# A change to a kernel

A Trainium2 kernel in raw Bass. Each change is traced through the code before it is run; then its result is given, and at the end why.

## The inputs

From the reference program:

~~~python
D_MODEL = 1024
BATCH = 1
SEQ = 256
DEPTH = 2
DEC_BATCH = 8
DEC_SEQ = 4
PAST_LEN = 1024
PAGE_SIZE = 128
N_EVEN = (DEPTH + 1) // 2
N_ODD = DEPTH // 2
D_FF = 2816
EPS = 1e-6
H_A = 8
DH_A = 64
H_IDX = 16
D_IDX = 64
TOPK_MAX = 256
IDX_Q_BLOCK = 64
H_B = 8
DH_B = 64
R_DECAY = 64
R_AAA = 64
R_GATE = 128
D_B_IN = 3 * H_B * DH_B + R_DECAY + R_AAA + R_GATE
LNX_EPS = 64e-5
H_C = 4
DK_C = 64
DV_C = 128
ROPE_BASE = 10000.0
H_D = 4
DK_D = 64
DV_D = 128
CONV_W = 4
CHUNK = 64
D_AB_IN = 3 * H_A * DH_A + H_IDX * D_IDX + D_IDX + H_IDX + D_B_IN
D_AB_OUT = H_A * DH_A + H_B * DH_B
D_CD_IN = 2 * H_C * DK_C + 2 * H_C * DV_C + 2 * H_D * DK_D + 2 * H_D * DV_D + 2 * H_D
D_CD_OUT = H_C * DV_C + H_D * DV_D
kernel_name = 'hybrid_dsa_rwkv7_retnet_mlstm_step'
F32 = jnp.float32
~~~

The reference program's inputs, by name, type and shape:

~~~text
x_prompt: float32 [1, 256, 1024]
x_sample: float32 [8, 4, 1024]
cache_k: float32 [1, 80, 128, 8, 64]
cache_v: float32 [1, 80, 128, 8, 64]
cache_kidx: float32 [1, 80, 128, 64]
state_rwkv: float32 [1, 8, 8, 64, 64]
state_shift: float32 [1, 8, 1792]
state_ret: float32 [1, 8, 4, 64, 128]
state_mlstm_C: float32 [1, 8, 4, 128, 64]
state_mlstm_n: float32 [1, 8, 4, 64]
state_mlstm_m: float32 [1, 8, 4]
state_conv: float32 [1, 8, 3, 512]
page_table: int32 [8, 8]
norm_g: float32 [2, 6, 1024]
ffn_wg: float32 [2, 2, 1024, 2816]
ffn_wu: float32 [2, 2, 1024, 2816]
ffn_wd: float32 [2, 2, 2816, 1024]
ab_w_in: float32 [1, 1024, 4432]
ab_w_out: float32 [1, 1024, 1024]
kidx_g: float32 [1, 64]
rwkv_mu: float32 [1, 1792]
rwkv_w0: float32 [1, 512]
rwkv_w2: float32 [1, 64, 512]
rwkv_a0: float32 [1, 512]
rwkv_a2: float32 [1, 64, 512]
rwkv_g2: float32 [1, 128, 512]
rwkv_kk: float32 [1, 512]
rwkv_ka: float32 [1, 512]
rwkv_rk: float32 [1, 8, 64]
rwkv_lnx_g: float32 [1, 512]
rwkv_lnx_b: float32 [1, 512]
cd_w_in: float32 [1, 1024, 3080]
cd_w_out: float32 [1, 1024, 1024]
ret_gn: float32 [1, 4, 128]
conv_w: float32 [1, 4, 512]
conv_b: float32 [1, 512]
mlstm_if_b: float32 [1, 2, 4]
mlstm_gn: float32 [1, 4, 128]
~~~

## The kernel

This version passes the check below. Parts that the changes do not touch are left out, as marked.

~~~python
from collections import namedtuple
from contextlib import ExitStack
import numpy as np
import concourse.bass as bass
from concourse import mybir
F32 = mybir.dt.float32
I32 = mybir.dt.int32
ALU = mybir.AluOpType
ACT = mybir.ActivationFunctionType
AX_X = mybir.AxisListType.X
P = 128
D_MODEL, D_FF = 1024, 2816
KT = D_MODEL // P
FT = D_FF // P
TP = 256
NB, TS = 8, 4
NS = NB * TS
# ... lines 18 to 25 left out
class Chip:
    def __init__(self, nc, ctx, ins, outs):
        self.nc, self.ctx, self.ins, self.outs = nc, ctx, ins, outs
# ... lines 29 to 35 left out
        self.stores = 0
        sb, sem = self.sb, self.sem
# ... lines 38 to 46 left out
        self.ident = sb("ident", [P, P])
# ... lines 48 to 59 left out
        self.pair_done = sem("pair_done")
# ... lines 61 to 83 left out
    def sb(self, name, shape, dt=F32, ctx=None):
        return self.place(name, shape, dt, ctx)[0]
# ... lines 86 to 97 left out
    def sem(self, name):
        return self.ctx.enter_context(self.nc.semaphore(name))
# ... lines 100 to 142 left out
def split_pair(c, dve, first, u, i=0):
# ... lines 144 to 189 left out
class Pre:
# ... lines 191 to 201 left out
    def act_sd(self, act, bank):
        c = self.c
        act.wait_ge(c.pre_sum, self.nth + 1)
        act.activation(self.sd[:, :], bank[:, 0:NT], ACT.Sqrt, scale=1.0 / D_MODEL,
                       bias=c.eps[:, 0:1]).then_inc(c.pre_sd, 1)
# ... lines 207 to 232 left out
class Tail:
# ... lines 234 to 264 left out
    def act(self, act, bank):
# ... lines 266 to 268 left out
        act.activation(self.sd[:, :], bank[:, 0:QT], ACT.Sqrt, scale=f2 / D_MODEL,
                       bias=c.eps[:, 0:1] if f2 == 1 else c.eps[:, 1:2]).then_inc(c.post_sd, 1)
# ... lines 271 to 372 left out
def ffn_stage(c, f, pre, next_gain, prefetch):
# ... lines 374 to 378 left out
    first, first_down = c.pairs, c.downs
# ... lines 380 to 382 left out
        def sb(n, shape, dt=F32):
            return c.sb(f"{n}{f}", shape, dt, ctx=ctx)
# ... lines 385 to 458 left out
    def vector(dve):
        def scale(u, i=0):
# ... lines 461 to 537 left out
        for half in range(2):
# ... lines 539 to 549 left out
def project_dve(c, dve, z, z_done, npairs, splits, first, pre):
    def take(u, i=0):
        dve.wait_ge(c.pair_done, i * RING + (first + u + 1))
# ... lines 553 to 588 left out
        mm = pe.matmul(c.banks[7][0:n, i:i + 1], c.rstd[0:1, t0:t0 + n], c.ones[0:1, 0:1], start=True, stop=True)
    mm.then_inc(rt_sum, 1)
CH = 5
L = 64
NP_ = CH * L
HP = 4
Z_R, Z_K, Z_V, Z_WA, Z_G = 16, 20, 24, 28, 29
# ... lines 596 to 602 stand in the diff
    S = {}
    for n in ("mix_loaded", "rows_loaded", "par_loaded", "state_loaded", "shift_ready", "mixed", "lora_in", "lora_sum", "lora_out", "ld_done", "w_done",
# ... lines 605 to 608 left out
        S[n] = c.stage_sem(n + "_rk")
    mu = par[:, 0:14]
    w0, a0, kkw, ka, rk, lng, lnb, omka = (par[:, 14 + 4 * j:18 + 4 * j] for j in range(8))
    wa2 = idx.cmask[:, :, :].rearrange("p a n -> p (a n)")
    shiftT = idx.shared_cols[:, 0:14 * NB].rearrange("p (j b) -> p j b", b=NB)
    seg = c.rstd
    spare = idx.wmask[:, :, :].rearrange("p a n -> p (a n)")
    pair_cols, bmask = spare[:, 0:8 * HP].rearrange("p (h n) -> p h n", h=HP), spare[:, 8 * HP:8 * HP + NB]
    id2, amask = z[:, 31, 0:L], z[:, 31, L:3 * L].rearrange("p (a n) -> p a n", a=2)
# ... lines 618 to 634 left out
    X = spare[:, 0:MATS].rearrange("p (n l) -> p n l", l=L)
    pair_rows = spare[0:8, MATS:MATS + HP * P].rearrange("p (h n) -> p h n", h=HP)
    I0 = spare[:, MATS + HP * P:MATS + HP * P + 2 * HP * L].rearrange("p (h a n) -> p h a n", h=HP, a=2)[:, :, :, 0:NS]
    gmask = spare[:, 2048:2048 + 2 * P].rearrange("p (a n) -> p a n", a=2)
# ... lines 639 to 645 left out
    B = c.banks
    free, early = [B[2], B[3], B[4], B[7]], [B[3], B[4], B[6], B[7]]
    r, k, v = z[:, Z_R:Z_R + 4], z[:, Z_K:Z_K + 4], z[:, Z_V:Z_V + 4]
    yT = f3
    def half(q):
# ... lines 651 to 662 stand in the diff
    def zeros(pool):
        pool.wait_ge(A["kv_used"], NB + 3)
        pool.memset(AR[:, :, :, NT:NP_], 0.0).then_inc(S["zeroed"], 1)
        pool.memset(BK[:, :, 4, :, NS:L], 0.0).then_inc(S["zeroed"], 1)
        pool.wait_ge(A["kv_used"], NB + 4)
        pool.memset(U[:, :, :, :, :], 0.0).then_inc(S["zeroed"], 1)
    def restricted_keys(pool):
        pool.wait_ge(S["x_out"], N_POWERS)
        for h in range(HP):
            pool.tensor_tensor(BKb[:, h], BKt[:, 4, h].rearrange("p (a n) -> p a n", a=1).to_broadcast([P, NB, P]),
                               bmask.rearrange("p (b a) -> p b a", a=1).to_broadcast([P, NB, P]), ALU.mult).then_inc(S["ub_done"], 1)
    def sample_decays(pool):
        for h in range(HP):
# ... lines 676 to 684 stand in the diff
        def step(out_, in0, in1, op):
            nonlocal n
            if n:
                pool.wait_ge(S["mixed"], n)
            pool.tensor_tensor(out_, in0, in1, op).then_inc(S["mixed"], 1)
# ... lines 690 to 706 stand in the diff
        step(ds, ds, rates(0, 14, NS), ALU.mult)
        step(zz[:, :, TP:NT], zz[:, :, TP:NT], ds, ALU.add)
        assert n == MIXED
    def rows_load(sp):
        sp.wait_ge(A["op_sum"], 8)
        sp.dma_start(pair_rows, c.ins["pair_rows"]).then_inc(S["rows_loaded"], 16)
        sp.wait_ge(A["ms_done"], 1)
        sp.dma_start(g2, c.ins["g2"]).then_inc(S["par_loaded"], 16)
    def last_loads(sp):
# ... lines 716 to 723 stand in the diff
        c.store(sp, c.outs["rwkv_p"], ST[:, 1])
        sp.wait_ge(S["y_sum"], 5)
# ... lines 726 to 728 left out
        c.store(sp, c.outs["rwkv_s"], s0t[:, :, :, :])
    def last_tokens(dve):
        zz = z[:, 16:30]
        dve.tensor_copy(zlast[:, :, 0:1], zz[:, :, TP - 1:TP])
        dve.tensor_copy(zlast[:, :, 1:1 + NB], zz[:, :, TP + TS - 1:NT:TS]).then_inc(S["shift_ready"], 1)
    def inputs(dve, ln):
        dve.wait_ge(S["mixed"], MIXED)
# ... lines 736 to 776 left out
    def chunks(dve, ln):
# ... lines 778 to 883 left out
    def decay_inputs(act):
        act.wait_ge(S["mixed"], MIXED)
        act.activation(decay_in, decay_in, ACT.Tanh).then_inc(S["lora_in"], 1)
    def decays_out(act):
# ... lines 888 to 891 left out
    def rates_out(act):
# ... lines 893 to 897 left out
    def decays(act):
# ... lines 899 to 903 left out
        act.activation(e2, e2, ACT.Exp, scale=-1.0).then_inc(S["w_done"], 1)
    def chunks_out(act):
# ... lines 906 to 919 left out
        for c_ in range(CH):
            act.wait_ge(S["dve_grp"], 16 + c_)
            act.activation(AKV[:, c_], B[4 + (15 + c_) % 4][:, 0:256].rearrange("p (h n) -> p h n", h=HP), ACT.Copy).then_inc(S["act_out"], 1)
        n = 0
        for it in range(1, 6):
            src, dst = (it - 1) % 2, it % 2
            for g, (m0, m1) in enumerate(GROUPS[it > 1]):
# ... lines 927 to 929 left out
                act.activation(PW[dst][:, m0:m1], B[g][:, 0:w].rearrange("p (m n) -> p m n", n=L), ACT.Copy).then_inc(S["pw_out"], 1)
                if it < 5:
                    act.wait_ge(S["pwt_sum"], n)
                    act.activation(PWT[dst][:, m0:m1], B[3 + g][:, 0:w].rearrange("p (m n) -> p m n", n=L), ACT.Copy).then_inc(S["pwt_out"], 1)
        for h in range(HP):
            act.activation(e3[:, h], Gt[:, h], ACT.Copy, scale=lng[:, h:h + 1]).then_inc(S["lora_out"], 1)
        act.wait_ge(S["i0_sum"], 1)
        act.activation(I0[:, :, :, :], B[5][:, 0:256].rearrange("p (h a t) -> p h a t", h=HP, a=2), ACT.Copy).then_inc(S["i0_out"], 1)
# ... lines 938 to 942 left out
        def outputs(c_, n, bank):
            act.wait_ge(S["y_sum"], n)
            w = L if c_ < 4 else NS
            act.activation(yT[:, :, c_ * L:c_ * L + w], B[bank][:, 0:HP * w].rearrange("p (h t) -> p h t", h=HP), ACT.Copy).then_inc(S["y_out"], 1)
# ... lines 947 to 958 left out
        for k_ in range(4):
            act_mask(act, c.xhi[:, k_], ymix[:, k_]).then_inc(out.ymix_high, 1)
# ... lines 961 to 964 left out
        act.activation(rows8, B[6][0:8, 0:NT], ACT.Sqrt, scale=1.0 / 64, bias=c.eps[0:8, 3:4]).then_inc(S["root_done"], 1)
        act.wait_ge(S["var_all"], HP)
        for h in range(HP):
# ... lines 968 to 974 stand in the diff
            pe.matmul(c.banks[h][:, 0:NT], wa2[0:64, h * P:h * P + P], decay_in, start=True, stop=True).then_inc(S["lora_sum"], 1)
    def key_squares(pe):
        pe.wait_ge(S["ld_done"], 1)
        for h in range(HP):
            mm = pe.matmul(B[1][0:8, 0:NT], pair_cols[:, h], f2[:, h], start=(h == 0), stop=(h == HP - 1))
        mm.then_inc(S["kk_sum"], 1)
    def rate_products(pe):
        for h in range(HP):
            pe.matmul(early[h][:, 0:NT], wa2[64:128, h * P:h * P + P], z[64:128, Z_WA], start=True, stop=True).then_inc(S["lora_sum"], 1)
# ... lines 984 to 988 left out
    def decays_taken(pe):
        pe.wait_ge(S["lora_out"], HP)
    def rates_taken(pe):
# ... lines 992 to 998 stand in the diff
        pe.wait_ge(S["lora_out"], 3 * HP)
        pe.wait_ge(S["mixed"], MIXED)
# ... lines 1001 to 1010 left out
    def chunk_products(pe):
# ... lines 1012 to 1054 left out
        for it in range(1, 6):
            src, dst = (it - 1) % 2, it % 2
# ... lines 1057 to 1193 left out
                out.product(pe, n, k_)
        for k_ in range(4, KT):
# ... lines 1196 to 1202 stand in the diff
GROUPS = (((0, 8), (8, 16), (16, 20)), ((0, 8), (8, 16)))
N_POWERS = 1 + len(GROUPS[0]) + 4 * len(GROUPS[1])
# ... lines 1205 to 1209 left out
NPG = 8
# ... lines 1211 to 1217 stand in the diff
SCALE_A = 64 ** -0.5
class IndexKeys:
    def __init__(self, c, ctx):
        self.table = c.sb("table", [1, NB * NPG], I32, ctx=ctx)
        self.keys = c.sb("index_keys", [P, NB, PAST], ctx=ctx)
        self.table_loaded, self.landed = c.stage_sem("table_loaded"), c.stage_sem("index_keys_landed")
        self.par_loaded = c.stage_sem("par_loaded_ds")
# ... lines 1225 to 1232 left out
    def read_numbers(self, sp, c, *sequences):
        for b in sequences:
            self.numbers[b] = [sp.value_load(self.table[0:1, bass.ds(b * NPG + j, 1)], min_val=0, max_val=c.n_pool - 1) for j in range(NPG)]
def dsa_stage(c, z, vtok, ymix, ymix_lo, idx, pre, joined):
    nc = c.nc
    npairs, stream, first = 16, c.ins["w_ab"], c.pairs
# ... lines 1239 to 1242 left out
    S = {n: c.stage_sem(n + "_ds") for n in (
        "ki_sq", "ki_sum", "ki_sd", "ki_done", "wi_done", "qi_done", "qz_zero", "qz_done",
        "ip_sum", "ip_rel", "ip_acc", "is_sum", "is_rel", "is_used", "is_out",
        "tp_max", "tp_rep", "mp_done", "q_moved", "ts_max", "ms_done",
        "sp_sum", "ri_done", "nb_done", "sp_exp", "pn_done", "pt_sum", "pt_out", "op_sum", "op_out",
        "ks_sum", "ks_out", "mb_sum", "mb_done", "ss_nb", "ss_exp", "ss_norm", "st_sum", "st_out", "pv_sum", "pv_out", "kv_used")}
    kv_landed = [c.stage_sem(f"kv_landed{i}") for i in range(6)]
    S["par_loaded"] = idx.par_loaded
    with ExitStack() as ctx:
        def sb(n, shape, dt=F32):
            return c.sb(n + "_ds", shape, dt, ctx=ctx)
        table, kix = idx.table, idx.keys
        kidg, cmask, nmask, nmask32, esel, wmask, bsel = idx.kidg, idx.cmask, idx.nmask, idx.nmask32, idx.esel, idx.wmask, idx.bsel
        two_pages, rt, par = sb("two_pages", [P, 1024]), sb("rt", [P, 3]), sb("par", [P, 14 + 8 * HP])
        assert c.top <= c.below_whi
        c.top = c.below_whi
        eight_pages = sb("eight_pages", [P, NPG, 512])
        shared = sb("shared", [P, 160 + 1536 + 16 + 2 * KEYS])
        early = ymix[:, 0:4].rearrange("p a t -> p (a t)")
        wip, wsel = early[:, 0:32], early[:, 32:160].rearrange("p (g n) -> p g n", g=4)
        qi = early[:, 160:672].rearrange("p (b a h t) -> p b a h t", b=NB, a=2, h=8)
# ... lines 1264 to 1270 stand in the diff
        sc = spare[:, 3 * 512:3 * 512 + 2 * KEYS].rearrange("p (g n) -> p g n", g=2)
        kisq, kisd = (spare[:, 3 * 512 + i * NT:3 * 512 + (i + 1) * NT] for i in range(2))
        ip, work = ymix[:, 4:6, 0:TP], z[:, 10:12, 0:TP]
        mp = z[:, 8:10, 0:TP]
        above = ymix[0:NS, 4:8].rearrange("p a t -> p (a t)")[:, 0:KEYS]
# ... lines 1276 to 1278 left out
        signs = moved
        least, newest = (quarters[0:NS, QW + 5 * KS + 16 * i:QW + 5 * KS + 16 * i + 16] for i in range(2))
        n_above, n_equal, kth = (sb(n, [NS, 1]) for n in ("n_above", "n_equal", "kth"))
# ... lines 1282 to 1288 stand in the diff
        ring_kv = c.ring[:, :].rearrange("p (s u) a k m -> p s (u a k m)", s=2)
        kix_kv = kix[:, :].rearrange("p (s b) n -> p s (b n)", s=2)
# ... lines 1291 to 1294 left out
        rk = recurrence(c, z, ymix, ymix_lo, idx, S, par, zlast, shared, eight_pages, two_pages, joined)
        KEY_SLOTS = (0, 1, 2, 3, 0, 1, 2, 3)
        KEY_LOADS = (1, 1, 1, 1, 2, 2, 2, 2)
        VALUE_SLOTS = (4, 5, 0, 1, 2, 3, 4, 5)
# ... lines 1299 to 1305 left out
        B = c.banks
        q, k, qz_src, ki = z[:, 0:4], z[:, 4:8], z[:, 8:16], z[:, 30]
        def half(u):
            return slice(u * 64, u * 64 + 64)
        def quarter(s):
            return slice(s * NS, s * NS + NS)
        def sync(sp):
            def load(src, b, slot, js=range(NPG), signal=None):
                for j in js:
                    sp.dma_start(page_of(slot, j),
                                 c.ins[src][bass.ds(idx.numbers[b][j], 1)].rearrange("a p n -> (a p) n")).then_inc(kv_landed[slot if signal is None else signal], 16)
            def load_halves(src, b, slots_of, used):
                for u in range(2):
                    sp.wait_ge(S["kv_used"], used - 1 + u)
                    for e in range(2):
                        load(src, b + e, slots_of[b + e], range(4 * u, 4 * u + 4), 4 + u)
            send_pair_loop(c, sp, stream, RING, 3)
            sp.wait_ge(idx.table_loaded, 16)
            idx.read_numbers(sp, c, 0)
            send_pairs(c, sp, stream, 16, 1)
            idx.read_numbers(sp, c, 1)
            send_pairs(c, sp, stream, 17, 1)
# ... lines 1328 to 1347 stand in the diff
            c.store(sp, c.outs["k"], z[:, 4:8])
# ... lines 1349 to 1354 stand in the diff
                for b in (2, 3):
                    load("cache_v", b, VALUE_SLOTS[b], range(4 * u, 4 * u + 4))
            for b in (4, 5):
                load("cache_v", b, VALUE_SLOTS[b])
            rk.rows_load(sp)
            load_halves("cache_v", 6, VALUE_SLOTS, 10)
            sp.wait_ge(c.stored, 48)
            sp.wait_ge(S["ki_done"], 1)
            c.store(sp, c.outs["kidx"], ki[0:64])
            rk.last_loads(sp)
# ... lines 1365 to 1384 stand in the diff
        def tensor(pe):
            def values_in(i, ks):
                project_values(c, pe, first + npairs, lambda i, mm: mm.then_inc(*((v_sum, 1) if i < 2 else (c.pair_done, 2))), (i,), ks)
            def index_scores(i):
                if i >= 2:
                    pe.wait_ge(S["ip_rel"], 2 * i - 2)
                for e in range(2):
                    for t in range(2):
                        p_, w = (i + t) % 2, SEEN[t]
                        mm = pe.matmul(B[(2 * i + t) % 4][:, e * w:(e + 1) * w], qz_src[half(p_), 2 * (i // 2) + e, t * P:(t + 1) * P],
                                       ki[half(p_), 0:w], start=True, stop=True)
                        if e == 1:
                            mm.then_inc(S["ip_sum"], 1)
# ... lines 1398 to 1402 left out
            pe.wait_ge(S["par_loaded"], 112)
# ... lines 1404 to 1415 left out
            pe.wait_ge(S["qi_done"], 1)
            pe.wait_ge(S["wi_done"], 1)
            pe.wait_ge(S["ip_rel"], 16)
# ... lines 1419 to 1432 left out
            for n in range(12):
                g, ch = n // 3, n % 3
                c0, w = CHUNKS[ch]
                if ch == 0:
                    pe.wait_ge(idx.landed, 16 * NB * NPG)
# ... lines 1438 to 1447 left out
            def probs_out(h):
# ... lines 1449 to 1457 stand in the diff
                pe.wait_ge(S["pt_out"], h + 1)
                if h == 0:
                    pe.wait_ge(S["is_rel"], 12)
# ... lines 1461 to 1467 stand in the diff
                    pe.wait_ge(v_done, 3)
# ... lines 1469 to 1475 left out
                for ch, (c0, w) in enumerate(CHUNKS):
                    for h in range(HP):
                        for b in four:
                            kb = slots[KEY_SLOTS[b]].rearrange("p (j h n) -> p j h n", j=NPG, h=HP)
                            rhs = kb[:, 4 * ch:4 * ch + 4, h] if ch < 2 else k[:, h, TP:NT]
                            mm = pe.matmul(B[5 + ch][32 * (b % 4):32 * (b % 4) + 32, 0:w], qz[:, b, h], rhs, start=(h == 0), stop=(h == HP - 1))
# ... lines 1482 to 1484 left out
            for h in range(8):
                if h == 0:
# ... lines 1487 to 1497 stand in the diff
                if h == 7:
# ... lines 1499 to 1515 left out
            pe.wait_ge(S["pt_out"], 8)
# ... lines 1517 to 1541 left out
            def pages_landed(seqs):
                for b in seqs:
                    pe.wait_ge(kv_landed[VALUE_SLOTS[b]], 128 * VALUE_LOADS[b])
# ... lines 1545 to 1555 left out
            sample_values(range(4), range(6, NPG + 1)).then_inc(S["kv_used"], 2)
# ... lines 1557 to 1563 left out
            sample_values(range(4, 8), range(4, NPG + 1)).then_inc(S["kv_used"], 2)
            rk.value_products(pe)
            heads_transposed(0)
            heads_transposed(1)
            rk.chunk_products(pe)
        def pt_out(act, h):
# ... lines 1570 to 1576 stand in the diff
            act.dma_start(idx.table[:, :], c.ins["table"]).then_inc(idx.table_loaded, 16)
            act.wait_ge(idx.table_loaded, 16)
            with act.Fori(0, NB) as b:
                for j in range(NPG):
                    page = act.value_load(idx.table[0:1, bass.ds(b * NPG + j, 1)], min_val=0, max_val=c.n_pool - 1)
                    act.dma_start(idx.keys[:, bass.ds(b, 1), j * P:(j + 1) * P].rearrange("p a n -> p (a n)"),
                                  c.ins["cache_i"][bass.ds(page, 1)].rearrange("a p n -> (a p) n")).then_inc(idx.landed, 16)
            def value_rows(i):
# ... lines 1585 to 1587 left out
                else:
                    act.wait_ge(c.pair_done, first + npairs + 2)
                act.activation(vtok[0:n, i], B[4 + i][0:n, :], ACT.Copy, scale=rt[0:n, i:i + 1]).then_inc(v_done, 1)
            act.wait_ge(z_done, npairs)
            act.activation(kisq[:, :], ki, ACT.Square).then_inc(S["ki_sq"], 1)
            act.wait_ge(v_sum, 1)
            for i, (t0, n) in enumerate(TOK):
                act.activation(rt[0:n, i:i + 1], B[7][0:n, i:i + 1], ACT.Copy).then_inc(rt_ready, 1)
            act.wait_ge(rt_ready, 3)
            act.wait_ge(S["ki_sum"], 1)
            act.activation(kisd[:, :], B[0][:, 0:NT], ACT.Sqrt, scale=1.0 / 64, bias=c.eps[:, 0:1]).then_inc(S["ki_sd"], 1)
            for n in range(16):
                act.wait_ge(S["ip_sum"], n + 1)
# ... lines 1601 to 1603 left out
                act.activation(rel4[:, n % 4, 0:w], B[n % 4][:, 0:w], ACT.Relu).then_inc(S["ip_rel"], 1)
# ... lines 1605 to 1615 left out
            act.wait_ge(S["qz_zero"], 2)
            for h in range(HP):
                for p_ in range(2):
                    last = act.activation(qz[half(p_), :, h, (2 * h + p_) * TS:(2 * h + p_) * TS + TS],
                                          q[half(p_), h, TP:NT].rearrange("p (b t) -> p b t", t=TS), ACT.Copy)
            last.then_inc(S["qz_done"], 1)
            def keys_out(g):
                for ch, (c0, w) in enumerate(CHUNKS):
                    act.wait_ge(S["ks_sum"], 4 * g + 4)
                    act.activation(sc[:, g, c0:c0 + w], B[5 + ch][:, 0:w], ACT.Copy).then_inc(S["ks_out"], 1)
# ... lines 1626 to 1639 stand in the diff
                    pt_out(act, h - 1)
                if h == 1:
                    keys_out(0)
            norm(7)
            pt_out(act, 7)
            keys_out(1)
            rk.decay_inputs(act)
            rk.decays_out(act)
            for g in range(2):
                act.wait_ge(S["ss_nb"], g + 1)
                act.activation(sc[:, g], sc[:, g], ACT.Exp, scale=SCALE_A, bias=nbs[:, g:g + 1], accum_out=rss[:, g:g + 1]).then_inc(S["ss_exp"], 1)
            def weights_out(g):
                for m in range(3):
                    act.wait_ge(S["st_sum"], 3 * g + m + 1)
                    if m < 2:
                        act.activation(pts[:, g, 4 * m:4 * m + 4], B[m][:, :].rearrange("p (j r) -> p j r", j=4), ACT.Copy).then_inc(S["st_out"], 1)
                    else:
                        act.activation(pts[0:NS, g, 8], B[m][0:NS, 0:P], ACT.Copy).then_inc(S["st_out"], 1)
            def values_out(g):
                act.wait_ge(S["kv_used"], NB + 2 * g + 3)
                act.activation(pa_flat[:, g], B[5 + g][:, :], ACT.Copy).then_inc(S["pv_out"], 1)
# ... lines 1661 to 1667 left out
        def vector(dve):
            def ln(ins):
                c.link(dve, "dve", ins)
            project_dve(c, dve, z, z_done, npairs, npairs + 2, first, pre)
            dve.wait_ge(S["par_loaded"], 112)
# ... lines 1673 to 1678 left out
                              ALU.mult).then_inc(S["wi_done"], 1)
            dve.wait_ge(S["qz_zero"], 1)
# ... lines 1681 to 1686 stand in the diff
                dve.wait_ge(S["ip_rel"], 2 * i + 2)
                for e in range(2):
                    for t in range(2):
# ... lines 1690 to 1692 left out
                        w = SEEN[t]
# ... lines 1694 to 1699 left out
            for i in range(KP // 8):
                for t in range(2):
                    if i:
                        dve.wait_ge(S["tp_rep"], n - 1)
                    dve.max(t8[:, t], work[:, t, 0:SEEN[t]]).then_inc(S["tp_max"], 1)
                    n += 1
                for t in range(2):
                    dve.wait_ge(S["tp_max"], n - 1 + t)
                    seen = work[:, t, 0:SEEN[t]]
# ... lines 1709 to 1711 left out
            dve.tensor_tensor(mp[:, :, :], work[:, :, :], cmask[:, :, :], ALU.add).then_inc(S["mp_done"], 1)
# ... lines 1713 to 1719 stand in the diff
                dve.wait_ge(S["sp_exp"], h + 1)
                dve.reciprocal(ri[:, bf], rs[:, bf]).then_inc(S["ri_done"], 1)
            def out(hp):
                dve.wait_ge(S["op_sum"], 2 * hp + 2)
# ... lines 1724 to 1730 stand in the diff
            ln(dve.tensor_tensor(wq, iq[:, 0:KS], signs, ALU.mult))
            def level(i):
# ... lines 1733 to 1743 left out
            def join_quarters():
                dve.wait_ge(S["ts_max"], SORTED)
# ... lines 1746 to 1749 left out
            def merge_level(i):
# ... lines 1751 to 1753 left out
                dve.wait_ge(S["ts_max"], SORTED + 1 + i)
                dve.tensor_tensor(bv[0:96, :, 0], av[0:96, :, 0], av[0:96, :, 1], ALU.max)
                dve.tensor_tensor(bv[0:96, :, 1], av[0:96, :, 0], av[0:96, :, 1], ALU.min).then_inc(S["ts_max"], 1)
            def sorting(i0, i1):
                for i in range(i0, i1):
# ... lines 1759 to 1762 left out
                    else:
                        merge_level(i - SORTED - 1)
            def threshold():
                dve.wait_ge(S["ts_max"], SORTED + 9)
                ln(dve.tensor_copy(moved[quarter(0)], pa_[quarter(2)]))
                ln(dve.scalar_tensor_tensor(pb_[quarter(0)], pa_[quarter(0)], -1.0, moved[quarter(0)], ALU.mult, ALU.min))
                ln(dve.tensor_tensor(pa_[quarter(0), 0:128], pb_[quarter(0), 0:128], pb_[quarter(0), 128:256], ALU.max))
# ... lines 1770 to 1776 stand in the diff
                ln(dve.max(least[:, 8:16], pb_[quarter(0), 0:16]))
                ln(dve.scalar_tensor_tensor(least, least, -1.0, newest, ALU.mult, ALU.max))
                ln(dve.tensor_reduce(kth[:, :], least, AX_X, ALU.min))
                ln(dve.tensor_scalar(above, iss[:, :], kth[:, 0:1], None, ALU.is_gt))
                dve.tensor_reduce(n_above[:, :], above, AX_X, ALU.add)
                ln(dve.tensor_scalar(iss[:, :], iss[:, :], kth[:, 0:1], None, ALU.is_equal))
            def select():
                dve.tensor_scalar(n_equal[:, :], n_above[:, :], -1.0, float(KS), ALU.mult, ALU.add)
                ln(dve.tensor_tensor_scan(rank[:, :], c.ones[0:NS, 0:1].to_broadcast([NS, KEYS]), iss[:, :], 0.0, ALU.mult, ALU.add))
                ln(dve.scalar_tensor_tensor(rank[:, :], rank[:, :], n_equal[:, 0:1], iss[:, :], ALU.is_le, ALU.mult))
                ln(dve.tensor_tensor(rank[:, :], rank[:, :], above, ALU.add))
# ... lines 1788 to 1794 stand in the diff
                if STEPS[h] == STEPS[h + 1]:
                    norm(h)
                else:
# ... lines 1798 to 1809 stand in the diff
                    n = 3 * g + ch
# ... lines 1811 to 1813 left out
            def largest(g):
                dve.wait_ge(S["mb_done"], 3 * g + 3)
                ln(dve.tensor_reduce(mxs[:, g:g + 1], sc[:, g], AX_X, ALU.max))
                dve.tensor_scalar(nbs[:, g:g + 1], mxs[:, g:g + 1], -SCALE_A, None, ALU.mult).then_inc(S["ss_nb"], 1)
# ... lines 1818 to 1828 left out
            for g in range(2):
                dve.wait_ge(S["pv_sum"], g + 1)
                for h in range(8):
                    src = B[6 * g][half(h % 2), (h // 2) * P:(h // 2) * P + P].rearrange("p (b h t) -> p b h t", b=4, h=8)
                    last = dve.tensor_copy(ymix[half(h % 2), h // 2, TP + 16 * g:TP + 16 * g + 16].rearrange("p (b t) -> p b t", t=TS), src[:, :, h])
            last.then_inc(joined.ymix_made, 1)
# ... lines 1835 to 1840 left out
class CdParams:
    def __init__(self, c, ctx):
        def sb(n, shape, src=None):
            t = c.sb(n + "_cm", shape, ctx=ctx)
            self.loads.append((t, src or n))
            return t
        self.loads = []
        self.loaded = c.stage_sem("cd_params_loaded")
        self.par = sb("par", [P, 8 + 4 * 5 + 2], "cd_par")
# ... lines 1850 to 1864 left out
    def load(self, c, eng):
        for t, src in self.loads:
            eng.dma_start(t[:], c.ins[src]).then_inc(self.loaded, 16)
def cd_stage(c, z, vtok, ymix, ymix_lo, params, pre, out):
    npairs, stream, first = 8, c.ins["w_cd"], c.pairs
# ... lines 1870 to 1875 left out
    S = {n: c.sem(n + "_cm") for n in (
        "n_loaded", "rs_loaded", "c_loaded", "rot_sum", "rope_done", "qdec_done", "ext_pad", "conv_out", "conv_done", "silu_done",
        "gate_x", "gate_ln", "gate_arg", "gate_exp", "s_sum", "s_out", "kt_sum", "kt_out", "y_sum", "y_out", "rp_sum", "rp_out",
        "vb_done", "rn_sum", "rn_out", "gut_sum", "m_sum", "e_arg", "e_exp", "qk_sum", "a_done", "emj_sum", "emj_out", "sq_sum", "qsc_done",
        "wt_sum", "c_kept", "kd_sum", "kd_out", "num_sum", "h_done", "cp_sum", "cp_out", "kb_done", "cn_sum", "cn_out", "n_sum", "n_out",
        "mean_sum", "yc_done", "yc_sq", "var_sum", "var_sd", "var_rows", "var_all", "var_used", "gates_done", "padded")}
    with ExitStack() as ctx:
        def sb(n, shape, dt=F32):
            return c.sb(n + "_cm", shape, dt, ctx=ctx)
        rt = sb("rt", [P, 3])
        p_ = params
        par, ifb, cs, rot, dmask, dms, gq, wS, lmask, lms = p_.par, p_.ifb, p_.cs, p_.rot, p_.dmask, p_.dms, p_.gq, p_.wS, p_.lmask, p_.lms
# ... lines 1888 to 1928 left out
        B = c.banks
        vc, vd = vtok[:, 0:3], vtok[:, 3:6]
        Q, K, GC, OG = z[:, 0:2], z[:, 2:4], z[:, 4:8], z[:, 12:16]
        def half(u):
            return slice(u * 64, u * 64 + 64)
# ... lines 1934 to 1988 left out
            def ln(ins):
                c.link(dve, "dve", ins)
# ... lines 1991 to 2471 left out
        self.c, self.name, self.first, self.ymix_lo, self.banks = c, name, first, ymix_lo, banks
        self.pairs_split = 4 if name == "ab_out" else 2
        self.out_sum, self.slot_free = c.sem(f"out_sum_{name}"), c.sem(f"states_stored_{name}")
# ... lines 2475 to 2481 left out
        mm = three_products(pe, c.banks[self.banks[n]][:, 0:NT], c.whi[:, s, n % 2, k], c.ring_lo[:, s, n % 2, k], c.xhi[:, k], self.ymix_lo[:, k],
                            k == 0, k == KT - 1)
        if k == KT - 1:
            mm.then_inc(*((c.pair_done, 1) if n % 2 else (self.out_sum, 1)))
def out_stage(c, name, ymix, ymix_lo, gain, next_gain, prefetch, sent=0, joined=None):
# ... lines 2487 to 2493 left out
    first = c.pairs
# ... lines 2495 to 2556 left out
def program(nc, ins, outs):
    with ExitStack() as ctx:
# ... lines 2559 to 2576 left out
        with ExitStack() as mixer:
            z = c.sb("z", [P, 32, NT], ctx=mixer)
            vtok = c.sb("vtok", [P, 3, 512], ctx=mixer)
            ymix, ymix_lo = c.two_types("ymix", [P, KT, NT], mixer)
            with ExitStack() as attention:
                idx = IndexKeys(c, attention)
                joined = JoinedOut(c, "ab_out", c.pairs + 18, ymix_lo, (7, 0, 1, 6, 4, 5, 4, 5))
# ... lines 2584 to 2589 left out
        with ExitStack() as mixer:
            z = c.sb("z2", [P, 16, NT], ctx=mixer)
            vtok = c.sb("vtok2", [P, 6, 512], ctx=mixer)
            ymix, ymix_lo = c.two_types("ymix2", [P, KT, NT], mixer)
            with ExitStack() as mix:
                params = CdParams(c, mix)
                joined = JoinedOut(c, "cd_out", c.pairs + 13, ymix_lo, (1, 4, 5, 0, 2, 3, 2, 3))
# ... lines 2597 to 2610 left out
def lay_out_rwkv(m, i):
# ... lines 2612 to 2624 left out
    seg = np.ones(NT, np.float32)
    seg[0:TP:L] = 0
    seg[TP::TS] = 0
    m["seg"] = np.tile(seg, (P, 1))
# ... lines 2629 to 2631 left out
    m["gmask"] = np.tile(np.stack(g, 1), (2, 1, 1)).astype(np.float32)
    m["amask"] = np.tile(np.stack([(t < s_), (t < s_) & same], 1), (2, 1, 1)).astype(np.float32)
    m["bmask"] = np.tile((s_ < NS) & (s_ // TS == np.arange(NB)[None]), (2, 1)).astype(np.float32)
    m["id2"] = np.tile(np.eye(L, dtype=np.float32), (2, 1))
def lay_out_dsa(m, i):
# ... lines 2637 to 2650 left out
    b2, par, hp, tt = row // 64, row // 32 % 2, row // 4 % 8, row % 4
# ... lines 2652 to 2655 left out
def lay_out_cd(m, i):
# ... lines 2657 to 2667 left out
    par, hrow = np.arange(P) // 64, np.arange(4)
# ... lines 2669 to 2693 left out
    seg = np.ones(NT, np.float32)
    seg[0] = 0
# ... lines 2696 to 2731 left out
def unpack(r):
# ... lines 2733 to 2735 left out
    shift = token_major(r["shift"])
# ... lines 2737 to 2749 left out
def kernel(**inputs):
# ... lines 2751 to 2755 left out
    ins = {name: nc.dram_tensor(f"in_{name}", a.shape, _mybir.dt.from_np(a.dtype), kind="ExternalInput").ap()
           for name, a in laid.items()}
    outs = {name: nc.dram_tensor(f"out_{name}", shape, _mybir.dt.float32, kind="ExternalOutput").ap()
# ... lines 2759 to 2762 left out
~~~

## The check

Each version is built for the chip and then run in the instruction-level simulator with its race detector on. The run must end, and the outputs must be finite and agree with the reference within bounds. A version can fail by a data race, a semaphore race, a deadlock, NaN or inf, wrong values, a read of memory that it has not written, or a refusal by the build. The simulator fills memory that was never written with NaN and refuses most reads of bytes that still belong to an earlier tile.

## Change 1, to the kernel above

~~~diff
--- before.py
+++ after.py
@@ -596,7 +596,7 @@
 EXP_HALF = float(np.exp(-0.5))
 MIXED = 27
 Recurrence = namedtuple("Recurrence", (
-    "first_loads", "lora_loads", "zeros", "restricted_keys", "sample_decays", "mixing", "last_tokens", "rates_taken", "rows_load", "last_loads", "stores", "inputs", "chunks", "decay_inputs", "decays_out", "rates_out", "decays_taken", "decays", "chunks_out",
+    "rates_load", "shift_store", "mask_load", "first_loads", "lora_loads", "zeros", "restricted_keys", "sample_decays", "mixing", "last_tokens", "rates_taken", "rows_load", "last_loads", "stores", "inputs", "chunks", "decay_inputs", "decays_out", "rates_out", "decays_taken", "decays", "chunks_out",
     "decay_products", "key_squares", "rate_products", "key_norms", "value_products", "chunk_products"))
 def recurrence(c, z, ymix, ymix_lo, idx, A, par, zlast, shared, pages, small, out):
     nc = c.nc
@@ -651,12 +651,18 @@
         return slice(q * 64, q * 64 + 64)
     def bc(ap, shape):
         return ap.to_broadcast(shape)
+    def rates_load(pool):
+        pool.dma_start(par[:, 0:14 + 7 * HP], c.ins["rk_par"]).then_inc(S["mix_loaded"], 16)
     def first_loads(pool):
+        pool.wait_ge(S["mix_loaded"], 16)
         pool.wait_ge(A["wi_done"], 1)
-        pool.wait_ge(A["ip_rel"], 16)
-        for dst, src in ((par[:, 0:14 + 7 * HP], "rk_par"), (shiftT, "shiftT"), (seg[:, :], "seg"), (pair_cols, "pair_cols"), (bmask, "bmask"),
-                         (id2, "id2"), (amask, "amask"), (gmask, "gmask")):
+        for dst, src in ((shiftT, "shiftT"), (seg[:, :], "seg"), (pair_cols, "pair_cols"), (bmask, "bmask"), (id2, "id2"), (amask, "amask")):
             pool.dma_start(dst, c.ins[src]).then_inc(S["mix_loaded"], 16)
+    def mask_load(sp):
+        sp.dma_start(gmask, c.ins["gmask"]).then_inc(S["par_loaded"], 16)
+    def shift_store(sp):
+        sp.wait_ge(S["shift_ready"], 1)
+        sp.dma_start(c.outs["shift"], zlast[:, :, :]).then_inc(out.slot_free, 16)
     def lora_loads(pool):
         pool.wait_ge(A["mp_done"], 1)
         pool.dma_start(wa2, c.ins["wa2"]).then_inc(S["mix_loaded"], 16)
@@ -676,9 +682,7 @@
             pool.wait_ge(S["ss_add"], h + 1)
             pool.tensor_tensor(s0t[:, :, h], s0t[:, :, h], bc(e1[:, h, TP + TS - 1:NT:TS].rearrange("p (b a) -> p b a", a=1), [P, NB, L]),
                                ALU.mult).then_inc(S["ss_out"], 1)
-    def mixing(pool):
-        pool.wait_ge(S["mix_loaded"], 16 * 8)
-        lora_loads(pool)
+    def mixing(pool, between):
         pool.wait_ge(S["shift_ready"], 1)
         zz = z[:, 16:30]
         n = 0
@@ -690,17 +694,21 @@
             n += 1
         def rates(j0, j1, w):
             return mu[:, j0:j1].rearrange("p (j a) -> p j a", a=1).to_broadcast([P, j1 - j0, w])
-        d = shared[:, 0:2 * (TP - 1)].rearrange("p (j t) -> p j t", j=2)
+        room = ymix[:, 6:8].rearrange("p a t -> p (a t)")
+        d = room[:, 0:2 * (TP - 1)].rearrange("p (j t) -> p j t", j=2)
         for j in range(0, 14, 2):
+            if j == 10:
+                between()
             pair = zz[:, j:j + 2]
             step(d, pair[:, :, 0:TP - 1], pair[:, :, 1:TP], ALU.subtract)
             step(d, d, rates(j, j + 2, TP - 1), ALU.mult)
             step(pair[:, :, 1:TP], pair[:, :, 1:TP], d, ALU.add)
-        first = shared[:, 0:14].rearrange("p (j a) -> p j a", a=1)
+        pool.wait_ge(S["mix_loaded"], 16 * 7)
+        first = room[:, 0:14].rearrange("p (j a) -> p j a", a=1)
         step(first, zz[:, :, 0:1], rates(0, 14, 1), ALU.mult)
         step(zz[:, :, 0:1], zz[:, :, 0:1], first, ALU.subtract)
-        ds = shared[:, 0:14 * NS].rearrange("p (j n) -> p j n", j=14)
-        d4 = shared[:, 0:14 * NS].rearrange("p (j b t) -> p j b t", j=14, t=TS)
+        ds = room[:, 0:14 * NS].rearrange("p (j n) -> p j n", j=14)
+        d4 = room[:, 0:14 * NS].rearrange("p (j b t) -> p j b t", j=14, t=TS)
         zs = zz[:, :, TP:NT].rearrange("p a (b t) -> p a b t", t=TS)
         step(d4[:, :, :, 1:TS], zs[:, :, :, 0:TS - 1], zs[:, :, :, 1:TS], ALU.subtract)
         step(d4[:, :, :, 0], shiftT[:, :, :], zs[:, :, :, 0], ALU.subtract)
@@ -716,8 +724,6 @@
         sp.wait_ge(S["prod_done"], HP)
         sp.dma_start(s0t, c.ins["s0t"]).then_inc(S["state_loaded"], 16)
     def stores(sp):
-        sp.wait_ge(S["shift_ready"], 1)
-        sp.dma_start(c.outs["shift"], zlast[:, :, :]).then_inc(out.slot_free, 16)
         sp.wait_ge(S["dve_grp"], 15)
         send_pairs(c, sp, c.ins["w_ab_out"], 0, 1)
         sp.wait_ge(S["st_out"], 4)
@@ -968,7 +974,7 @@
             act.wait_ge(out.ymix_made, 2 + h)
             act_mask(act, c.xhi[:, 4 + h], ymix[:, 4 + h]).then_inc(out.ymix_high, 1)
     def decay_products(pe):
-        pe.wait_ge(S["mix_loaded"], 16 * 9)
+        pe.wait_ge(S["mix_loaded"], 16 * 8)
         pe.wait_ge(S["lora_in"], 1)
         pe.wait_ge(A["pt_out"], 8)
         for h in range(HP):
@@ -992,7 +998,7 @@
         pe.wait_ge(S["lora_out"], 2 * HP)
     def value_products(pe):
         pe.wait_ge(S["lora_in"], 2)
-        pe.wait_ge(S["par_loaded"], 16)
+        pe.wait_ge(S["par_loaded"], 32)
         pe.wait_ge(S["ar_done"], 1)
         for h in range(HP):
             pe.matmul(free[h][:, 0:NT], g2[:, h * P:h * P + P], gate_in, start=True, stop=True).then_inc(S["lora_sum"], 1)
@@ -1196,7 +1202,7 @@
             for n in range(4):
                 out.product(pe, n, k_)
         pe.wait_ge(S["ss_add"], HP)
-    return Recurrence(first_loads=first_loads, lora_loads=lora_loads, zeros=zeros, restricted_keys=restricted_keys, sample_decays=sample_decays, mixing=mixing, last_tokens=last_tokens, rates_taken=rates_taken, rows_load=rows_load, last_loads=last_loads, stores=stores,
+    return Recurrence(rates_load=rates_load, shift_store=shift_store, mask_load=mask_load, first_loads=first_loads, lora_loads=lora_loads, zeros=zeros, restricted_keys=restricted_keys, sample_decays=sample_decays, mixing=mixing, last_tokens=last_tokens, rates_taken=rates_taken, rows_load=rows_load, last_loads=last_loads, stores=stores,
                       inputs=inputs, chunks=chunks, decay_inputs=decay_inputs, decays_out=decays_out, rates_out=rates_out, decays_taken=decays_taken, decays=decays, chunks_out=chunks_out,
                       decay_products=decay_products, key_squares=key_squares, rate_products=rate_products, key_norms=key_norms, value_products=value_products,
                       chunk_products=chunk_products)
@@ -1211,7 +1217,7 @@
 QW = KS + 8
 LEVELS = tuple((m, m >> e) for m in (1 << i for i in range(8)) for e in range(m.bit_length()))
 SORTED = len(LEVELS)
-STEPS = (4, 8, 26, 32, SORTED + 1, SORTED + 5, SORTED + 9, SORTED + 9, SORTED + 9)
+STEPS = (4, 8, 20, 24, 28, 32, SORTED + 1, SORTED + 9, SORTED + 9)
 KEYS = PAST + NS
 SEEN = (P, TP)
 CHUNKS = ((0, 512), (512, 512), (PAST, NS))
@@ -1264,7 +1270,7 @@
         t8 = early[:, 672:688].rearrange("p (t n) -> p t n", t=2)
         qz = shared[:, 672:1696].rearrange("p (b h n) -> p b h n", b=NB, h=HP)
         iss, rank = (shared[0:NS, 1712 + i * KEYS:1712 + (i + 1) * KEYS] for i in range(2))
-        zlast = sb("zlast", [P, 14, 1 + NB])
+        zlast = early[:, 688:688 + 14 * (1 + NB)].rearrange("p (j b) -> p j b", j=14)
         spare = c.down[:, :].rearrange("p s k m -> p (s k m)")
         rel4 = spare[:, 0:4 * 512].rearrange("p (u n) -> p u n", u=4)
         rel = rel4[:, 0:3]
@@ -1282,7 +1288,7 @@
         xflat = c.xscratch[:, :].rearrange("p k t -> p (k t)")
         pa = xflat[:, 0:4 * TP].rearrange("p (a b t) -> p a b t", a=2, b=2)
         pa_flat = xflat[:, 0:4 * TP].rearrange("p (g n) -> p g n", g=2)
-        pt = xflat[:, 4 * TP:8 * TP].rearrange("p (a b t) -> p a b t", a=2, b=2)
+        pt = xflat[:, 4 * TP:4 * TP + 6 * P].rearrange("p (a n) -> p a n", a=2)
         mx, nb_, rs, ri = (sb(n, [P, 2, 2]) for n in ("mx", "nb", "rs", "ri"))
         mxs, nbs, rss, ris = (sb(n, [P, 2]) for n in ("mxs", "nbs", "rss", "ris"))
         pts = c.xscratch2[:, :].rearrange("p k t -> p (k t)")[:, 0:9 * 2 * P].rearrange("p (g j r) -> p g j r", g=2, j=9)
@@ -1328,20 +1334,25 @@
             for dst, src in ((idx.kidg[:, :], "kidg"), (idx.cmask[:, :, :], "cmask"), (idx.nmask[:, :], "nmask"), (idx.nmask32[:, :], "nmask32"),
                              (idx.esel[:, :], "esel"), (idx.wmask[:, :, :], "wmask"), (idx.bsel[:, :, :], "bsel")):
                 sp.dma_start(dst, c.ins[src]).then_inc(idx.par_loaded, 16)
+            idx.read_numbers(sp, c, 2, 3)
             sp.wait_ge(c.pair_done, first + npairs)
             load("cache_k", 0, KEY_SLOTS[0])
             load("cache_v", 1, VALUE_SLOTS[1])
-            idx.read_numbers(sp, c, 2, 3)
+            load("cache_v", 0, VALUE_SLOTS[0], range(3, NPG))
+            rk.shift_store(sp)
+            idx.read_numbers(sp, c, 4, 5)
+            sp.wait_ge(S["qi_done"], 1)
+            sp.wait_ge(S["ip_sum"], 16)
+            sp.dma_start(signs, c.ins["signs"]).then_inc(idx.par_loaded, 16)
             sp.wait_ge(c.pair_done, first + npairs + 2)
             load("cache_k", 1, KEY_SLOTS[1])
+            rk.mask_load(sp)
             for u in range(4):
                 sp.wait_ge(S["is_sum"], 3 * u + 2)
                 load("cache_k", 2 + u // 2, KEY_SLOTS[2 + u // 2], range(4 * (u % 2), 4 * (u % 2) + 4))
             sp.wait_ge(S["is_used"], 12)
-            load("cache_v", 0, VALUE_SLOTS[0])
-            idx.read_numbers(sp, c, 4, 5)
+            load("cache_v", 0, VALUE_SLOTS[0], range(3))
             idx.read_numbers(sp, c, 6)
-            idx.read_numbers(sp, c, 7)
             sp.wait_ge(v_done, 3)
             c.store(sp, c.outs["v_p"], vtok[:, 0:2])
             c.store(sp, c.outs["v_s"], vtok[0:NS, 2])
@@ -1349,6 +1360,8 @@
             for u in range(2):
                 sp.wait_ge(S["kv_used"], 2 + 2 * u)
                 for b in range(4, 8):
+                    if u == 0 and b == 7:
+                        idx.read_numbers(sp, c, 7)
                     load("cache_k", b, KEY_SLOTS[b], range(4 * u, 4 * u + 4))
             for u in range(2):
                 sp.wait_ge(S["kv_used"], 6 + 2 * u)
@@ -1365,20 +1378,19 @@
             rk.stores(sp)
             stores_done(c, sp)
         def gpsimd(pool):
+            rk.rates_load(pool)
             pool.wait_ge(z_done, 1)
             pool.memset(qi[:, :, :, :, :], 0.0).then_inc(S["qz_zero"], 1)
-            pool.wait_ge(S["qi_done"], 1)
-            pool.wait_ge(S["ip_sum"], 16)
-            pool.dma_start(signs, c.ins["signs"]).then_inc(S["q_moved"], 16)
-            pool.wait_ge(c.pair_done, first + npairs + 2)
-            pool.wait_ge(S["qz_zero"], 1)
-            pool.memset(qz[:, :, :, :], 0.0).then_inc(S["qz_zero"], 1)
             rk.first_loads(pool)
+            def queries_cleared():
+                pool.wait_ge(c.pair_done, first + npairs + 2)
+                pool.memset(qz[:, :, :, :], 0.0).then_inc(S["qz_zero"], 1)
+            rk.mixing(pool, queries_cleared)
+            rk.lora_loads(pool)
             pool.wait_ge(S["is_out"], 2)
             for s in range(4):
                 pool.dma_start(iss[:, s * KS:(s + 1) * KS], iq[quarter(s), 0:KS]).then_inc(S["q_moved"], 16)
                 pool.dma_start(iss[:, PAST + s * 8:PAST + s * 8 + 8], iq[quarter(s), KS:QW]).then_inc(S["q_moved"], 16)
-            rk.mixing(pool)
             rk.zeros(pool)
             rk.restricted_keys(pool)
             rk.sample_decays(pool)
@@ -1449,9 +1461,8 @@
                 pe.wait_ge(S["pn_done"], h + 1)
                 if h >= 2:
                     pe.wait_ge(S["pt_out"], h - 1)
-                for kt in range(2):
-                    for t in range(2):
-                        mm = pe.transpose(B[2 + h % 2][:, kt * TP + t * P:kt * TP + t * P + P], pa[:, h % 2, t, kt * P:kt * P + P], c.ident[:, :])
+                for i, (kt, t) in enumerate(((0, 0), (0, 1), (1, 1))):
+                    mm = pe.transpose(B[2 + h % 2][:, i * P:i * P + P], pa[:, h % 2, t, kt * P:kt * P + P], c.ident[:, :])
                 mm.then_inc(S["pt_sum"], 1)
             def values(h):
                 hp, p_ = h // 2, h % 2
@@ -1461,7 +1472,8 @@
                 if p_ == 0 and hp >= 1:
                     pe.wait_ge(S["op_out"], hp)
                 for kt in range(2):
-                    mm = pe.matmul(B[4][half(p_), 0:TP], vtok[:, kt, h * 64:h * 64 + 64], pt[:, h % 2, kt], start=(kt == 0), stop=(kt == 1))
+                    mm = pe.matmul(B[4][half(p_), kt * P:TP], vtok[:, kt, h * 64:h * 64 + 64], pt[:, h % 2, kt * TP:kt * P + TP], start=(kt == 0), stop=(kt == 1),
+                                   skip_group_check=True)
                 mm.then_inc(S["op_sum"], 1)
             def key_scores(g):
                 if g == 0:
@@ -1487,11 +1499,11 @@
                     pe.wait_ge(S["mp_done"], 1)
                 if h >= 2:
                     pe.wait_ge(S["sp_exp"], h - 1)
-                out = [B[h % 2][:, t * TP:(t + 1) * TP] for t in range(2)]
+                out = [B[h % 2][:, t * P:t * P + SEEN[t]] for t in range(2)]
                 for t in range(2):
-                    pe.matmul(out[t], q[half(h % 2), h // 2, t * P:(t + 1) * P], k[half(h % 2), h // 2, 0:TP], start=(t == 0), stop=False, skip_group_check=True)
+                    pe.matmul(out[t], q[half(h % 2), h // 2, t * P:(t + 1) * P], k[half(h % 2), h // 2, 0:SEEN[t]], start=(t == 0), stop=False, skip_group_check=True)
                 for t in range(2):
-                    mm = pe.matmul(out[t], c.ident[:, :], mp[:, t], start=False, stop=True, skip_group_check=True)
+                    mm = pe.matmul(out[t], c.ident[:, :], mp[:, t, 0:SEEN[t]], start=False, stop=True, skip_group_check=True)
                 mm.then_inc(S["sp_sum"], 1)
                 if h == 1:
                     key_scores(0)
@@ -1570,7 +1582,7 @@
             act.wait_ge(S["pt_sum"], h + 1)
             if h >= 2:
                 act.wait_ge(S["op_sum"], h - 1)
-            act.activation(pt[:, h % 2], B[2 + h % 2][:, :].rearrange("p (k n) -> p k n", k=2), ACT.Copy).then_inc(S["pt_out"], 1)
+            act.activation(pt[:, h % 2], B[2 + h % 2][:, 0:3 * P], ACT.Copy).then_inc(S["pt_out"], 1)
         def scalar(act):
             pre.act_sd(act, B[6])
             act.wait_ge(z_done, 1)
@@ -1626,14 +1638,14 @@
             def norm(h):
                 act.wait_ge(S["ri_done"], h + 1)
                 for t in range(2):
-                    ins = act.activation(pa[:, h % 2, t], pa[:, h % 2, t], ACT.Copy, scale=ri[:, h % 2, t:t + 1])
+                    ins = act.activation(pa[:, h % 2, t, 0:SEEN[t]], pa[:, h % 2, t, 0:SEEN[t]], ACT.Copy, scale=ri[:, h % 2, t:t + 1])
                 ins.then_inc(S["pn_done"], 1)
             for h in range(8):
                 if h >= 1:
                     norm(h - 1)
                 act.wait_ge(S["nb_done"], h + 1)
                 for t in range(2):
-                    ins = act.activation(pa[:, h % 2, t], B[h % 2][:, t * TP:(t + 1) * TP], ACT.Exp, scale=SCALE_A, bias=nb_[:, h % 2, t:t + 1],
+                    ins = act.activation(pa[:, h % 2, t, 0:SEEN[t]], B[h % 2][:, t * P:t * P + SEEN[t]], ACT.Exp, scale=SCALE_A, bias=nb_[:, h % 2, t:t + 1],
                                          accum_out=rs[:, h % 2, t:t + 1])
                 ins.then_inc(S["sp_exp"], 1)
                 if h >= 1:
@@ -1681,6 +1693,7 @@
             for p_ in range(2):
                 last = dve.tensor_copy(qi[half(p_), :, p_], qz_src[half(p_), :, TP:NT].rearrange("p h (b t) -> p b h t", t=TS))
             last.then_inc(S["qi_done"], 1)
+            rk.last_tokens(dve)
             ln(dve.tensor_copy(ip[:, :, :], cmask[:, :, :]))
             n = 0
             for i in range(8):
@@ -1713,7 +1726,8 @@
             def head(h):
                 bf = h % 2
                 dve.wait_ge(S["sp_sum"], h + 1)
-                ln(dve.tensor_reduce(mx[:, bf], B[bf][:, :].rearrange("p (t n) -> p t n", t=2), AX_X, ALU.max))
+                dve.tensor_reduce(mx[:, bf, 0:1], B[bf][:, 0:P], AX_X, ALU.max)
+                ln(dve.tensor_reduce(mx[:, bf, 1:2], B[bf][:, P:P + TP], AX_X, ALU.max))
                 dve.tensor_scalar(nb_[:, bf], mx[:, bf], -SCALE_A, None, ALU.mult).then_inc(S["nb_done"], 1)
             def norm(h):
                 bf = h % 2
@@ -1724,7 +1738,7 @@
                 dve.tensor_copy(ymix[:, hp, 0:TP], B[4][:, 0:TP]).then_inc(S["op_out"], 1)
             dve.wait_ge(S["is_used"], 12)
             dve.wait_ge(S["mp_done"], 1)
-            dve.wait_ge(S["q_moved"], 16)
+            dve.wait_ge(idx.par_loaded, 128)
             dve.tensor_copy(iq[:, 0:KS], B[5][:, 0:KS]).then_inc(S["is_out"], 1)
             dve.tensor_tensor(iq[:, KS:QW], B[5][:, KS:QW], nmask[:, 0:8], ALU.add).then_inc(S["is_out"], 1)
             dve.wait_ge(S["is_out"], 1)
@@ -1770,7 +1784,7 @@
                 ln(dve.tensor_tensor(pb_[quarter(0), 0:64], pa_[quarter(0), 0:64], pa_[quarter(0), 64:128], ALU.max))
                 ln(dve.tensor_tensor(pa_[quarter(0), 0:32], pb_[quarter(0), 0:32], pb_[quarter(0), 32:64], ALU.max))
                 ln(dve.tensor_tensor(pb_[quarter(0), 0:16], pa_[quarter(0), 0:16], pa_[quarter(0), 16:32], ALU.max))
-                dve.wait_ge(S["q_moved"], 144)
+                dve.wait_ge(S["q_moved"], 128)
                 dve.max(newest[:, 0:8], iss[:, PAST:KEYS])
                 ln(dve.max(least[:, 0:8], pb_[quarter(0), 0:16]))
                 ln(dve.match_replace(out=pb_[quarter(0), 0:16], in_to_replace=least[:, 0:8], in_values=pb_[quarter(0), 0:16], imm_value=TAKEN))
@@ -1788,7 +1802,6 @@
                 ln(dve.tensor_scalar(iss[:, :], rank[:, :], -NEG, NEG, ALU.mult, ALU.add))
                 dve.tensor_tensor(iss[:, PAST:KEYS], iss[:, PAST:KEYS], nmask32[:, :], ALU.add).then_inc(S["ms_done"], 1)
             sorting(0, STEPS[0])
-            rk.last_tokens(dve)
             dve.memset(newest[:, 8:16], TAKEN)
             for h in range(8):
                 head(h)
@@ -1798,12 +1811,12 @@
                     sorting(STEPS[h], STEPS[h] + 2)
                     norm(h)
                     sorting(STEPS[h] + 2, STEPS[h + 1])
-                if h >= 3 and h % 2:
+                if h in (3, 5):
                     out((h - 3) // 2)
-                if h == 5:
-                    threshold()
-                if h == 6:
-                    select()
+            threshold()
+            dve.wait_ge(joined.slot_free, 16)
+            out(2)
+            select()
             out(3)
             def masked(g):
                 for ch, (c0, w) in enumerate(CHUNKS):
~~~

### Trace

1. The hunks, in order.
- `Recurrence` gains `rates_load`, `shift_store`, `mask_load`.
- `rk_par` loads first on `mix_loaded`; `first_loads` waits for 16 and drops the `ip_rel` wait; `gmask` moves to SP on the `_rk` `par_loaded`; the shift store becomes `shift_store`.
- `mixing` takes `between`, uses `ymix[:, 6:8]` as scratch, waits `16 * 7` after the loop.
- `stores` loses the shift store. `decay_products` waits `16 * 8`; `value_products` waits 32.
- `STEPS` changes. `zlast` moves into `early[:, 688:814]`. `pt` shrinks to [2, 384].
- SP: values of sequence 0 split into pages 3..7 and 0..2; `signs` moves to SP on `idx.par_loaded`; `read_numbers` calls move.
- Pool: new order, `qz` memset inside `mixing`, `lora_loads` after it.
- PE, ACT, DVE: causal trimming to `SEEN[t]` in banks 0..4.
- DVE: `last_tokens` moves up; waits change to `idx.par_loaded` 128 and `q_moved` 128; `threshold`, `out(2)`, `select` follow the head loop, with a wait on `slot_free`.

2. `mix_loaded`. `rk_par` gives 16, and `first_loads` waits for it before issuing more. Six loads bring it to 112. `mixing` waits for `16 * 7` = 112 before Pool issues `wa2`, which gives 128 = `16 * 8`. The loop's `rates` read `par` after the wait for 16. Every wait is a full count with nothing else in flight. `par` is its own allocation.

3. `idx.par_loaded`. Seven loads give 112; PE and DVE wait for 112. Could the new `signs` increments fill that count? SP issues `signs` after `qi_done` 1 and `ip_sum` 16. DVE raises `qi_done` after its own wait for 112, and PE raises `ip_sum` after its wait. The DVE wait for 128 is then the full total. `q_moved` now carries 4 × 2 × 16 = 128, matching the new wait.

4. The `_rk` `par_loaded`. `gmask` and `g2` give 32, and `value_products` waits for both. Any waits on it in `inputs` and `chunks` would stand in left-out lines.

5. Loads into `wmask`. `pair_cols` and `bmask` take columns 0..39 after `wi_done`. The dropped `ip_rel` 16 wait may have guarded one of the old destinations. `gmask` at columns 2048..2303 now goes from SP after `ip_sum` 16 and `pair_done`. `id2` and `amask` go to `z[:, 31]`, `seg` to `c.rstd`, after `wi_done` only. The last readers of `wmask` and `z[:, 31]`, and the call of the `B[7]` matmul that reads `c.rstd`, stand in left-out lines; `wi_done` follows `project_dve` on DVE.

6. `zlast`. NT = 256 + 32 = 288, so `early` has 1152 columns. `zlast` takes 688..813, directly above `t8` (672..687). Flat columns 576..863 are `ymix[:, 2]`, whose first 256 (576..831) `out(2)` overwrites. `out(0)` writes 0..255 and `out(1)` 288..543, clear of it. `dve.wait_ge(joined.slot_free, 16)` stands before `out(2)` and the store raises 16. Can SP reach `shift_store`? It needs `shift_ready`, raised just after `qi_done` on DVE, which needs `qz_zero` 1 from Pool's first memset; no SP instruction behind the store feeds that. In `last_tokens` only the second copy increments, as before the change; `shift_ready` gates both the store and Pool's overwrite of `zz`.

7. `room` = `ymix[:, 6:8]`, 576 columns; `d` takes 510, `ds` 448. `ip` is `ymix[:, 4:6]`, disjoint. `above` covers flat 0..1055 of `ymix[0:32, 4:8]`, and `room` is 576..1151 there, so they overlap. Is the DVE write of `above` ordered after the last mixing step? `threshold` waits `q_moved` 128 before it. Pool issues those DMAs after `lora_loads` and the `is_out` wait, behind the last step `step(zz.., zz.., ds, add)`, which reads `ds`. No wait on `mixed` 27 stands between that step and the DMA issue. The Trainium skill, "GPSIMD Engine Reference", says the Q7 queues run per core in order and consecutive Pool instructions are no barrier across cores; descriptors come from cores 0 and 1, which own partitions 0..31, the very partitions of `above`. Each core finishes its share of the step first. Whether a detector counts a later Pool DMA as ordered behind a Pool read, the Trainium skill does not say. This remains an open risk.

8. `qz_zero`. The second memset lost `wait_ge(qz_zero, 1)`. `first_loads` waits `wi_done`, which does not imply it, but `mixing` waits `shift_ready`, raised after DVE's wait for `qz_zero` 1. The increments stay ordered. `between` runs at j = 10 and waits `pair_done` first + 18 from PE; no printed PE wait before it depends on Pool's later work.

9. Score banks. `out[0]` = columns 0..127, `out[1]` = 128..383. The first matmul has `start=True`; by the Trainium skill, "PSUM — Partial Sum Buffer", that clears the bits of the whole bank, so t = 1 overwrites and both mask matmuls add. DVE reduces 0..127 and 128..383; ACT reads the same ranges after `nb_done`. The first reduce has no `ln`, but the second reduce lies between it and the `tensor_scalar`, which waits on the second. The mask for t = 0 columns 128..255 was causal, so trimming keeps values.

10. Transposes. (0,0), (0,1), (1,1) read `pa[t=0, 0:128]`, `pa[t=1, 0:128]`, `pa[t=1, 128:256]`, all written by Exp. `pt` columns 0..255 hold keys 0..127 for all queries, 256..383 keys 128..255 for the upper queries. kt = 0: `pt[0:256]` into `B[4][.., 0:256]`; kt = 1: `pt[256:384]` into columns 128..255, adding. Shapes agree.

11. Sorting. `LEVELS` has 1 + … + 8 = 36 entries, so `STEPS` = (4, 8, 20, 24, 28, 32, 37, 45, 45). h = 5 runs 32..36, h = 6 runs 37..44, h = 7 only `norm`. Every gap for h = 0 to 6 is at least 2, and `ts_max` reaches 45 before `threshold`.

12. The delayed `out(2)`. It needs `op_sum` 6. PE `values(6)` waits `op_out` 3, and `values(5)` needs `pt_out` 6, from `norm(5)`. DVE `norm(7)` needs `sp_exp` 8; ACT before it runs `pt_out(5)`, needing `op_sum` 4, and `values(4)` needs `op_out` 2, given at h = 5. Scores of h = 7 must precede `values(6)` on PE; the old code had `head(7)` before `out(2)` too, so that order is forced already. `threshold`, before `out(2)`, needs `q_moved` 128, hence `mixing` and `mp_done`, none needing `values(6)`. No cycle appears.

13. SP loads. Slot 4 still receives 8 pages, 128 counts. Pages 3..7 now land after `pair_done` first + 16, pages 0..2 after `is_used` 12; `signs` follows `ip_sum` 16. `rel4` and `sc` occupy flat 0..3647 of `c.down`; the slot layout is left out. Numbers 2 and 3, 4 to 6, and 7 are each read before their loads; more value registers live earlier, with no total formable.

14. Weighing. Counts, shapes and bank flags agree, and no certain fault follows. Possible races: `room` against `above`, the early pages 3..7, the loads without `ip_rel`. The riskiest is the write of `above`, closed by `dve.wait_ge(S["q_moved"], 128)` through Pool's order. The version is expected to pass, with a data race the likeliest failure.

Verdict before the run: it passes the check (chance of passing: 62 in 100).

### Result

The version failed with a data race.

~~~text
RaceCondition: Single-core race (core 0)
WRITE(ymix_85) without proper synchronization with prior op READ(ymix_85) which is Pool instruction #98, but this WRITE is only synchronized with Pool instructions through #97.
Prior Instruction I-6649 :  PL TensorTensor wait:S[mixed_rk]>=26 out=[dt.float32@z_83_set+4864:[[9216, 128], [288, 14], [1, 32]]] in=[dt.float32@z_83_set+4864:[[9216, 128], [288, 14], [1, 32]], dt.float32@ymix_85_set+1728:[[2304, 128], [1, 448]]] op=AluOpType.add  update:S[mixed_rk]++1
Current Instruction I-6200 : DVE TensorScalarPtr wait:S[chain_dve]>=32 out=[dt.float32@ymix_85_set+1152:[[2304, 32], [1, 1056]]] in=[dt.float32@shared_ds_100_set+1712:[[3824, 32], [1, 1056]], dt.float32@kth_ds_103_set:[[1, 32], [1, 1]]] op0=AluOpType.is_gt reverse0=False op1=AluOpType.bypass reverse1=False apply_transpose=False is_tensor_scalar_addr=False is_scalar_tensor_tensor=False is_tensor_tensor_scan=False negate_second_output=False  update:S[chain_dve]++1
~~~

## Trying a fix

Step 7 of the trace found it: Pool instruction #98 (I-6649), which waits for `mixed_rk` 26, reads `room` flat 576..1023 of `ymix[:, 4:8]`, while DVE I-6200 writes `above`, flat 0..1055. Without a wait for 27, `q_moved` 128 carries Pool only through #97.

~~~diff
--- before.py
+++ after.py
@@ -716,4 +716,5 @@
         step(zz[:, :, TP:NT], zz[:, :, TP:NT], ds, ALU.add)
         assert n == MIXED
+        pool.wait_ge(S["mixed"], MIXED)
     def rows_load(sp):
         sp.wait_ge(A["op_sum"], 8)
~~~

Pool now waits for its 27th step before it issues `lora_loads` and the eight moves, so the existing DVE wait for `q_moved` 128 also covers #98. The step is already issued and waits on nothing behind it, so no cycle arises, and no count or space changes. What remains is a fault the first one hid: `gmask` readers in left-out lines, the early value pages, or the loads without `ip_rel`. Those weigh less than the cure. Chance of passing: 80 in 100.

The patched version passed the check.

The run confirms the cause: the race is gone and no second fault shows, though the version was not run on a chip. The patch cures the fault, because Pool's later DMAs now follow the completion of step 27. It gives up the overlap of that step with the issue of `wa2` and the eight moves. A wait on `mixed` in `threshold`, before the write of `above`, is another place to mend.

## Why change 1 failed

The checker's rule decides the case: a DMA issued later on Pool does not show that an earlier Pool compute read has finished, unless Pool waited for that read, by a wait or an explicit drain, before it issued the DMA; a wait on that read's own increment, direct or through a chain, does. The message shows it by crediting Pool only through the step before. In the kernel before the change the scratch lay in `shared`, so `above` overlapped nothing of it.

Harm on a chip is unsettled and not run. The Trainium skill, "GPSIMD Engine Reference", says that a pair of Q7 cores generates descriptors; the page "DMA: Bandwidth & Descriptors" names cores 0 and 1. That suggests an order the checker does not credit, and nothing printed or run here establishes that this order protects the read.

The trace in hindsight. Step 7 found the exact pair and noted "No wait on `mixed` 27 stands between that step and the DMA issue". It then argued "Each core finishes its share of the step first" and left the point as "an open risk". That assumed, unchecked, that Pool issue order means the read has completed. It also credited "GPSIMD Engine Reference" with naming cores 0 and 1 as the descriptor writers, where that page says only a pair of cores. Its premise that cores 0 and 1 own partitions 0..31 is false as a fixed rule: in a Pool compute instruction the cores are counted from the operand's start partition, and the two agree here only because the mixing operands start at partition 0. Step 14 went further and called the write of `above` "closed by `dve.wait_ge(S["q_moved"], 128)` through Pool's order", which step 7 had not established.

The printed code showed the gap. `step` waits on `mixed` even between consecutive Pool instructions, and the 27th increment is awaited in `inputs`, `decay_inputs` and on PE, but neither in `threshold` nor before Pool's `iss` DMAs.

The two other orders that step 14 doubted, the early pages and the dropped `ip_rel` wait, stand unchanged in the patched version, which passed the check. The lines that would settle them are left out, so they cannot be judged from the printed code.

To carry over. When a change moves an engine's scratch onto bytes that another engine later writes, check that the writer waits, directly or through a chain, for the completion of the last read of that scratch. The completion semaphore of a DMA issued later on the reader's queue does not supply that wait for a compute read, unless the queue itself waited for that read to complete, by a wait or an explicit drain, before it issued the DMA.
